# A change to a kernel

A Trainium2 kernel in raw Bass. Each change is traced through the code before it is run; then its result is given, and at the end why.

## The inputs

From the reference program:

~~~python
D_MODEL = 1024
BATCH = 1
SEQ = 256
DEPTH = 2
HEAD_DIM = 64
A_WIDTH = D_MODEL // 2
A_HEADS = A_WIDTH // HEAD_DIM
CHUNK = 128
B_WIDTH = D_MODEL // 2
CONV_WIDTH = 31
IN_WIDTH = 2 * A_WIDTH + 2 * B_WIDTH
ATTN_HEADS = D_MODEL // HEAD_DIM
DILATED_PATTERNS = ((128, 1), (512, 4), (2048, 16))
BLOCK = 128
ROPE_THETA = 10000.0
D_FF = 2816
FFN_CONV_WIDTH = 3
EPS = 1e-6
NEG = -1e30
DEPTH_2 = 1
N_BRANCH = 3
BRANCH_WIDTH = 512
SSM_HEADS = 8
SSM_HEAD_DIM = 64
SSM_INNER = 512
SSM_GROUPS = 2
SSM_STATE = 128
SSM_CONV = 4
SSD_CHUNK = 128
SSM_XBC = SSM_INNER + 2 * SSM_GROUPS * SSM_STATE
SB_HEADS = 4
SB_HEAD_DIM = 128
SB_INNER = 512
SB_BLOCK = 128
GDN_HEADS = 4
GDN_HEAD_DIM = 128
GDN_INNER = 512
GDN_CONV = 4
GDN_CHUNK = 64
MOE_GROUPS = 4
EXPERTS_PER_GROUP = 8
N_EXPERTS = 32
MOE_TOP_K = 2
EXPERT_FF = 512
MOE_BLOCK = 128
IN_SPLITS = (SSM_INNER, SSM_XBC, SSM_HEADS, 3 * SB_INNER, 3 * GDN_INNER, GDN_HEADS, GDN_HEADS, GDN_INNER, N_BRANCH * D_MODEL)
def setup_inputs(seed=0):
    out = dict(first_inputs(seed))
    for name, value in second_inputs(seed + 1).items():
        if name != "x":
            out[name + "_2"] = value
    return out
def setup_inputs(seed=0):
    import zlib
    import numpy as np
    out = dict(_drawn_inputs(seed))
    spreads = {}
    factors = {'even_b_in': 2.859,
     'even_v_ln_g': 6.631,
     'even_v_ln_b': 7.511,
     'even_b_s': 4.526,
     'even_conv_ln_g': 4.176,
     'even_conv_ln_b': 5.17,
     'odd_norm_g': 6.122,
     'ffn_norm_g': 2.906,
     'ffn_conv_b': 2.672,
     'norm_mix_2': 7.35,
     'norm_ffn_2': 6.083,
     'ssm_conv_b_2': 32.589,
     'ssm_d_2': 64.0,
     'ssm_norm_2': 29.573,
     'sb_q_norm_2': 8.0,
     'sb_k_norm_2': 8.0,
     'gdn_norm_2': 8.0,
     'b_group_2': 64.0,
     'b_router_2': 8.0}
    for name, (base, spread) in spreads.items():
        noise = np.random.default_rng([zlib.crc32(name.encode()), seed]).standard_normal(out[name].shape)
        drawn = base * np.exp(spread * noise) if base else spread * noise
        out[name] = jnp.asarray(drawn.astype(out[name].dtype))
    for name, factor in factors.items():
        out[name] = (out[name] * factor).astype(out[name].dtype)
    return out
~~~

## The kernel

This version passes the check below. Parts that the changes do not touch are left out, as marked.

~~~python
from contextlib import ExitStack
import numpy as np
import concourse.bass as bass
from concourse import mybir
F32 = mybir.dt.float32
F32R = mybir.dt.float32r
I32 = mybir.dt.int32
ALU = mybir.AluOpType
ACT = mybir.ActivationFunctionType
AX = mybir.AxisListType.X
ds = bass.ds
P = 128
T = 256
NT = T // P
D = 1024
KD = D // P
HALF = 512
KH = HALF // P
CONV = 31
FF = 2816
KF = FF // P
HEADS = 16
# ... lines 23 to 25 left out
RING = 4
# ... lines 27 to 38 left out
OUT1 = QKV1 + 3 * KD
# ... lines 40 to 45 left out
POOL_SLOT = 3
# ... lines 47 to 61 left out
def const_arrays():
# ... lines 63 to 68 left out
    swap = np.zeros((P, P), np.float32)
# ... lines 70 to 110 left out
class Arena:
    def __init__(self, tensor, size):
        self.t, self.at, self.size = tensor, 0, size
    def take(self, n):
        self.at += n
        assert self.at <= self.size, self.at
        return self.t[:, self.at - n:self.at]
def program(nc, A, out):
# ... lines 119 to 121 left out
    with ctx:
        def sb(name, shape, dt=F32):
            return ctx.enter_context(nc.sbuf_tensor(name, shape, dt))
        def sem(name):
            return ctx.enter_context(nc.semaphore(name))
# ... lines 127 to 136 left out
        mod = sb("mod", [P, 48])
        gains = sb("gains", [P, 2 * KD])
# ... lines 139 to 143 left out
        K, at = {}, 0
# ... lines 145 to 147 left out
        def col(name, i=0, n=1):
            a = cols[name][0] + i
            return colp[:, a:a + n]
        with ExitStack() as first_block:
            def sb1(name, shape, dt=F32, stack=first_block):
                return stack.enter_context(nc.sbuf_tensor(name, shape, dt))
            aring = sb1("aring", [P, ARING, 2 * D])
            w_hi, w_lo = sb1("w_hi", [P, RING, D], F32R), sb1("w_lo", [P, RING, D], F32R)
            r_hi, r_lo = sb1("r_hi", [P, KD, T], F32R), sb1("r_lo", [P, KD, T], F32R)
# ... lines 157 to 169 left out
        lin = [ctx.enter_context(nc.psum_tensor(f"lin{b}", [P, 512], F32)) for b in range(4)]
        stat = ctx.enter_context(nc.psum_tensor("stat", [P, 4, T], F32))
# ... lines 172 to 175 left out
        panel_done = sem("panel_done")
# ... lines 177 to 180 left out
        r_split = sem("r_split")
        bank_free = [sem(f"bank_free{b}") for b in range(4)]
# ... lines 183 to 190 left out
        r_hi_ready = sem("r_hi_ready")
        dve_step = sem("dve_step")
# ... lines 193 to 205 left out
        rot_ready = sem("rot_ready")
        qk_ready = sem("qk_ready")
        vt1_ready = sem("vt1_ready")
        vt1_copied = sem("vt1_copied")
# ... lines 210 to 215 left out
        pt_copied = sem("pt_copied")
        o_ready = sem("o_ready")
        o_copied = sem("o_copied")
        ada_loaded = [sem(f"ada_loaded{b}") for b in range(ARING)]
        ada_done = sem("ada_done")
        modrow_ready = sem("modrow_ready")
        mod_turned = sem("mod_turned")
        mod_read = sem("mod_read")
# ... lines 224 to 279 left out
        class Panels:
            def __init__(self, eng):
                self.eng, self.n, self.free = eng, 0, [0] * 4
            def done(self, j=0, it=None, per=RING):
                self.eng.wait_ge(panel_done, self.n + j + 1 if it is None else it * per + (self.n + j + 1))
                return (self.n + j) % RING
            def taken(self, j, it=None, per=1):
                b = (self.n + j) % RING
                v = self.free[b] + j // RING + 1
                self.eng.wait_ge(bank_free[b], v if it is None else it * per + v)
            def advance(self, k):
                for _ in range(k):
                    self.free[self.n % RING] += 1
                    self.n += 1
# ... lines 294 to 296 left out
            def settled(self):
                for b in range(4):
                    self.eng.wait_ge(bank_free[b], self.free[b])
# ... lines 300 to 310 left out
        xc0 = a.take(KH * T).rearrange("p (k t) -> p k t", k=KH)
        vt0 = a.take(NT * HALF).rearrange("p (c f) -> p c f", c=NT)
        ws0 = a.take(8 * P).rearrange("p (h t) -> p h t", h=8)
        wsm0 = a.take(8 * P).rearrange("p (h t) -> p h t", h=8)
        bs0 = a.take(4 * P).rearrange("p (j t) -> p j t", j=4)
        a = Arena(mixers_t, MIXERS)
        qk1 = a.take(16 * T).rearrange("p (k t) -> p k t", k=16)
        qs1 = a.take(2 * T).rearrange("p (k t) -> p k t", k=2)
        rc1 = a.take(2 * T).rearrange("p (k t) -> p k t", k=2)
        v1 = a.take(8 * T).rearrange("p (k t) -> p k t", k=8)
        vt1 = a.take(NT * D).rearrange("p (c f) -> p c f", c=NT)
        SC = 3 * P
        s1 = a.take(4 * SC).rearrange("p (b s) -> p b s", b=4)
        p1 = a.take(4 * SC).rearrange("p (b s) -> p b s", b=4)
        pt1 = a.take(4 * SC).rearrange("p (b s) -> p b s", b=4)
        mx1 = a.take(2 * HEADS)
        l1 = a.take(2 * HEADS)
        r1 = a.take(2 * HEADS)
        block = ctx.enter_context(nc.Block())
        def statbank(n):
            return stat[:, 2 * (n % 2):2 * (n % 2) + 2, :].rearrange("p a t -> p (a t)")
        def mixbank(n):
# ... lines 333 to 338 stand in the diff
        def _(sp):
            seen = Seen()
            n_panels = [0]
            panels_seen = Panels(sp)
            def load_panel(j=None, it=None, per=RING):
# ... lines 344 to 347 left out
                elif it is not None:
                    sp.wait_ge(panel_done, it * per + (n - RING + 1))
                elif n >= RING:
                    sp.wait_ge(panel_done, n - RING + 1)
# ... lines 352 to 436 left out
            for half in range(2):
                sp.wait_ge(ev("x_out"), 4 * half + 4)
                sp.dma_start(out[:, 4 * half:4 * half + 4, :], x[:, 4 * half:4 * half + 4, :]).then_inc(stored, 16)
            sp.wait_ge(stored, 32)
        @block.tensor
        def _(pe):
# ... lines 443 to 449 left out
            def bank(b, it=None, per=1, later=0):
                v = panels.free[b] + later
                if it is not None:
                    pe.wait_ge(bank_free[b], it * per + v)
                elif v:
                    pe.wait_ge(bank_free[b], v)
# ... lines 456 to 464 left out
            def split_linear(b, first=False):
# ... lines 466 to 470 left out
                mm.then_inc(panel_done, 1)
            def product(b, rhs, k=KD, first=False):
# ... lines 473 to 477 left out
                mm.then_inc(panel_done, 1)
            def linear(rhs, count, k=KD, first=False):
                for m in range(count):
                    b = split_panel() if rhs is None else panel()
                    bank(b)
                    if rhs is None:
                        split_linear(b, first and m == 0)
                    else:
                        product(b, rhs, k, first and m == 0)
                    panels.advance(1)
# ... lines 488 to 497 left out
            def project(rhs):
                for m in range(KD):
                    linear(rhs, 1)
# ... lines 501 to 504 left out
            def sums(src, groups, k):
# ... lines 506 to 508 left out
                for g in range(groups):
                    for i in range(k):
                        mm = pe.matmul(stat[:, g, :], K["ones"], src[:, g * k + i, :], start=i == 0, stop=i == k - 1,
                                       skip_group_check=True)
                mm.then_inc(sums_ready, 1)
                seen(ln_done)
            def mean(src, dst):
# ... lines 516 to 522 stand in the diff
                    split_linear(b, first=j == 0)
                with pe.Fori(1, KF // 2) as it:
                    for j in range(4):
                        b = split_panel(j, it)
                        bank(b, it)
                        split_linear(b)
# ... lines 529 to 536 stand in the diff
                        mm = split_matmul(downbank(m // 2)[:, (m % 2) * T:(m % 2 + 1) * T], (b, slice(m * P, (m + 1) * P)),
                                          parts, first and m % 2 == 0, last)
                    mm.then_inc(panel_done, 1)
                for k in (0, 1):
                    pe.wait_ge(act_tile, base + k + 1)
                    down(split_panel(k), slice(k, k + 1), k == 0, False)
                with pe.Fori(0, 4) as it:
# ... lines 544 to 553 stand in the diff
                pe.wait_ge(act_tile, base + KF)
                ends = [(split_panel(k), [t[:, k, :] for t in (hid_hi, hid_lo)]) for k in (KF - 2, KF - 1)]
                for pair in range(4):
                    for n, (b, parts) in enumerate(ends):
                        for m in (2 * pair, 2 * pair + 1):
                            mm = split_matmul(downbank(pair)[:, (m % 2) * T:(m % 2 + 1) * T], (b, slice(m * P, (m + 1) * P)),
                                              parts, False, n == 1)
                        if pair == 3:
                            mm.then_inc(panel_done, 1)
# ... lines 563 to 569 left out
            def modulation(bank, first, count):
                for a in range(first, first + count):
                    k = a % KD
                    pe.wait_ge(ada_loaded[a % ARING], 16 * (a // ARING + 1))
                    for q in range(4):
                        mm = pe.matmul(bank[32 * q:32 * q + 32, :], c_act[:, k:k + 1].to_broadcast([P, 32]),
                                       aring[:, a % ARING, q * 512:(q + 1) * 512], start=k == 0, stop=k == KD - 1,
                                       skip_group_check=True)
                    mm.then_inc(ada_done, 1)
            def modulation_columns(bank, chunk):
                pe.wait_ge(modrow_ready, chunk + 1)
                for i in range(4):
                    mm = pe.matmul(bank[:, 4 * i:4 * i + 4], modrow[:, chunk % 2, i * P:(i + 1) * P], K["ident"][:, 0:P:32],
                                   start=True, stop=True, skip_group_check=True)
                mm.then_inc(mod_turned, 1)
# ... lines 585 to 594 left out
            v_taken = list(panels.free)
            linear(h, 1)
            for b in range(4):
                pe.wait_ge(bank_free[b], v_taken[b])
# ... lines 599 to 603 left out
            modulation(statbank(1), 4, 1)
            panels.settled()
            pe.wait_ge(conv_step, CONV * KH)
            mean(cv0, lin[3][:, 0:T])
            for j in range(KH):
                pe.wait_ge(v_normed, j + 1)
                for c in range(NT):
                    mm = pe.transpose(mixbank(c)[:, j * P:(j + 1) * P], v0[:, j, c * P:(c + 1) * P], K["ident"])
                    if j == KH - 1:
                        mm.then_inc(vt_ready, 1)
            modulation(statbank(1), 5, 1)
            sums(sq[:, KH:2 * KH, :], 1, KH)
# ... lines 616 to 620 left out
                                   skip_group_check=True)
            mm.then_inc(mixed_ready, 1)
            modulation(statbank(1), 6, 2)
            pe.wait_ge(ya_ready, 1)
            modulation(mixbank(1), 8, 3)
# ... lines 626 to 659 stand in the diff
                    q, k = qk1[o:o + 64, i // 2, :], qk1[o:o + 64, 8 + i // 2, :]
# ... lines 661 to 692 stand in the diff
            for c in range(NT):
                for i in range(KD):
                    if c == 0:
                        pe.wait_ge(h_ready, seen(h_ready))
                    mm = pe.matmul(mixbank(0)[:, c * 16:(c + 1) * 16], h[:, i, c * P:(c + 1) * P], wsmall[:, i, 0:16],
                                   start=i == 0, stop=i == KD - 1, skip_group_check=True)
            mm.then_inc(ev("small_ready"), 1)
            linear(h, 8)
# ... lines 701 to 706 left out
            linear(h, 16)
# ... lines 708 to 713 left out
            def turned(dst, pairs, event):
# ... lines 715 to 717 left out
            def branch_panels(i, first, last):
                for j in range(first, last):
# ... lines 720 to 723 left out
                    else:
# ... lines 725 to 729 left out
                        mm.then_inc(panel_done, 1)
# ... lines 731 to 745 left out
            spread(stat, lambda i, c: adt[:, c, 4 + i:5 + i], K["upto"]).then_inc(ev("m_rows_ready"), 1)
# ... lines 747 to 781 left out
            spread(stat, lambda i, c: beta[:, c, i:i + 1], K["ident"]).then_inc(ev("g_beta_ready"), 1)
# ... lines 783 to 943 left out
            def moe_step(it, s):
# ... lines 945 to 968 left out
                mm.then_inc(M["D"], 1)
# ... lines 970 to 995 left out
        def _(act):
# ... lines 997 to 1002 left out
            def split_hi(upto):
                for n in range(next_split[0], upto):
                    next_split[0] = n + 1
                    if is_split(n):
                        act.wait_ge(panel_loaded[n % RING], 16 * (n // RING + 1))
                        act.wait_ge(panel_done, n - RING + 1)
                        act.activation(w_hi[:, n % RING, :], ring[:, n % RING, :], ACT.Copy).then_inc(w_hi_ready, 1)
            def split_hi_loop(n, it):
                act.wait_ge(panel_loaded[n % RING], it * 16 + 16 * (n // RING + 1))
                act.wait_ge(panel_done, it * RING + (n - RING + 1))
                act.activation(w_hi[:, n % RING, :], ring[:, n % RING, :], ACT.Copy).then_inc(w_hi_ready, 1)
            def round_rows():
                for k in range(KD):
                    act.wait_ge(h_whole, seen(h_whole))
                    act.activation(r_hi[:, k, :], h[:, k, :], ACT.Copy).then_inc(r_hi_ready, 1)
            def stream_norm(first=False, down=False, rows=True):
                for m in range(0, KD, 2 if down else 1):
                    if down:
                        act.wait_ge(bank_free[m // 2], panels.free[m // 2] + 1)
# ... lines 1022 to 1042 left out
            def take(dst, func=ACT.Copy, **kw):
                b = panels.done()
                act.activation(dst, lin[b][:, 0:T], func, **kw).then_inc(bank_free[b], 1)
                panels.advance(1)
                if panels.n > OUT0:
                    split_hi(panels.n + RING)
            def tap0(dst, b, w, bias):
                act.activation(dst, lin[b][:, 0:T], ACT.Identity, bias=bias, scale=w).then_inc(tap0_done, 1)
            def ffn(l, first=None):
                if first is not None:
                    first()
                w2 = cols["ffn_cw"][0] + (l * 3 + 2) * 2 * KF
                cb = cols["ffn_cb"][0] + l * 2 * KF
                act.activation(sgf[:, 0, 0:1], K["one"], ACT.Silu)
                with act.Fori(0, KF // 2) as it:
                    for j in range(4):
                        if j % 2 == 0:
                            act.wait_ge(act_tile, it * 2 + (1 + l * KF + j // 2))
                        b = panels.done(j, it)
                        tile = j // 2 + KF * (j % 2)
                        tap0(ub[:, j, :], b, colp[:, ds(it * 2 + (w2 + tile), 1)], colp[:, ds(it * 2 + (cb + tile), 1)])
                        if j % 2 == 1:
                            panels.taken(j - 1, it)
                            act.activation(sgf[:, j // 2, :], ub[:, j - 1, :], ACT.Silu).then_inc(silu_done, 1)
                        split_hi_loop(panels.n + j + RING, it)
                panels.advance(2 * KF)
                for n in range(4, 6):
                    split_hi_loop(panels.n + n, 0)
                with act.Fori(0, 4) as it:
                    for j in range(4):
                        split_hi_loop(panels.n + 6 + j, it)
                next_split[0] = panels.n + KF
                split_hi(min(panels.n + KF + 2, BLOCK2))
            act.wait_ge(consts_loaded, 48)
            stream_norm(first=True, rows=False)
            act.activation(c_act[:, :], col("c", 0, KD), ACT.Silu).then_inc(silu_done, 1)
# ... lines 1079 to 1085 left out
            def modulation_row(bank, chunk):
                act.wait_ge(ada_done, 8 * (chunk + 1))
                if chunk == 2:
                    act.wait_ge(mod_turned, 1)
                act.activation(modrow[:, chunk % 2, :], bank, ACT.Copy).then_inc(modrow_ready, 1)
            def squares(k, n):
                act.wait_ge(centred, n)
                act.activation(sq[:, k:k + KH, :], (xc0, sg0)[n - 1], ACT.Square).then_inc(sq_ready, 1)
# ... lines 1094 to 1098 left out
            split_hi(OUT0 + 2)
            gelu_u(3)
            for j in range(KH):
                act.wait_ge(v_scaled, j + 1)
                act.activation(v0[:, j, :], v0[:, j, :], ACT.Identity, bias=col("vln_b", j)).then_inc(v_normed, 1)
            squares(KH, 2)
            norm_rest(1, HALF, 1)
            split_hi(OUT0 + 4)
            act.wait_ge(ya_ready, 1)
            act.activation(r_hi[:, 0:KH, :], cat[:, 0:KH, :], ACT.Copy).then_inc(yb_ready, 1)
            act.wait_ge(yb_normed, 1)
            for j in range(KH):
                act.activation(cat[:, KH + j, :], cv0[:, j, :], ACT.Silu, bias=col("cln_b", j)).then_inc(act_step, 1)
                act.wait_ge(act_step, seen(act_step))
                act.activation(r_hi[:, KH + j, :], cat[:, KH + j, :], ACT.Copy).then_inc(yb_ready, 1)
            modulation_row(statbank(1), 0)
# ... lines 1115 to 1128 stand in the diff
                    for c, (a0, a1) in enumerate(((0, P), (P, 3 * P))):
                        ins = act.activation(p1[:, i % 4, a0:a1], s1[:, i % 4, a0:a1], ACT.Exp,
                                             bias=mx1[:, 2 * i + c:2 * i + c + 1], accum_out=l1[:, 2 * i + c:2 * i + c + 1])
                    ins.then_inc(exp_ready, 1)
                if i >= 2:
                    g = i - 2
# ... lines 1135 to 1143 stand in the diff
            ffn(1)
            def step(ins):
                ins.then_inc(act_step, 1)
                act.wait_ge(act_step, seen(act_step))
            def conv_tiles(dst, count, w, bias, done):
                for n in range(count + 1):
                    if n < count:
                        tap0(dst[:, n, :], panels.done(n), w(n), bias(n))
                    if n:
                        panels.taken(n - 1)
                        ins = act.activation(dst[:, n - 1, :], dst[:, n - 1, :], ACT.Silu)
                ins.then_inc(done, 1)
                panels.advance(count)
# ... lines 1157 to 1160 left out
            norm_rest(1, D)
            def shifted(half):
                for k in range(KD):
                    act.wait_ge(ev("h_scaled"), half * KD + k + 1)
                    act.activation(h[:, k, :], h[:, k, :], ACT.Identity, bias=mod[:, 3 * half * KD + k:3 * half * KD + k + 1])\
# ... lines 1166 to 1182 left out
            def gates(i, first, last):
                if i != BRANCHES[0] and first == 0:
                    act.wait_ge(gated, 8 * BRANCHES.index(i))
                for j in range(first, last):
                    if j % 3:
                        b = panels.done()
                        act.activation(gates8[:, 2 * (j // 3) + j % 3 - 1, :], lin[b][:, 0:T], ACT.Tanh, scale=0.5)\
                            .then_inc(bank_free[b], 1)
# ... lines 1191 to 1218 left out
            for n in range(1, 6):
                act.wait_ge(ev("g_w_ready"), n)
                act.activation(g_w, mixp[:, :, :], ACT.Copy).then_inc(ev("g_w_copied"), 1)
                gates(0, 3 + n, 4 + n)
            act.wait_ge(ev("g_solved"), 2)
            act.activation(g_w, mixp[:, :, :], ACT.Copy).then_inc(ev("g_wt_copied"), 1)
# ... lines 1225 to 1249 left out
            for g in range(4):
                act.wait_ge(ev("ht_turned"), g + 1)
                act.activation(h_tm_hi[:, g // 2, (g % 2) * 512:(g % 2 + 1) * 512], turn_bank(g), ACT.Copy).then_inc(ev("ht_hi"), 1)
# ... lines 1253 to 1262 left out
            def moe_step(it, s):
# ... lines 1264 to 1269 left out
                act.activation(e_yb, statbank(1), ACT.Copy).then_inc(M["yb"], 1)
# ... lines 1271 to 1279 left out
        def _(pool):
            for n in range(OUT0, OUT0 + RING):
                pool.wait_ge(w_hi_ready, splits_before(n) + 1)
                pool.tensor_tensor(w_lo[:, n % RING, :], ring[:, n % RING, :], w_hi[:, n % RING, :].bitcast(F32),
                                   ALU.subtract).then_inc(w_split_pool, 1)
            first = OUT0 + RING + (POOL_SLOT - OUT0) % RING
            with pool.Fori(0, (BLOCK2 - first + RING - 1) // RING) as it:
                pool.wait_ge(w_hi_ready, it * RING + (splits_before(first) + 1))
                pool.tensor_tensor(w_lo[:, POOL_SLOT, :], ring[:, POOL_SLOT, :], w_hi[:, POOL_SLOT, :].bitcast(F32),
                                   ALU.subtract).then_inc(w_split_pool, 1)
        @block.vector
        def _(dve):
            seen = Seen()
            panels = Panels(dve)
            def link(ins):
                ins.then_inc(dve_step, 1)
                dve.wait_ge(dve_step, seen(dve_step))
            next_split = [OUT0]
            def split_lo(upto):
                for n in range(next_split[0], upto):
                    next_split[0] = n + 1
                    if is_split(n):
                        split_lo_loop(n)
# ... lines 1303 to 1309 left out
            def split_stream(gain):
                dve.wait_ge(rs_ready, seen(rs_ready))
                for k in range(KD + 2):
# ... lines 1313 to 1315 left out
                    if k >= 2:
                        dve.wait_ge(r_hi_ready, seen(r_hi_ready))
                        dve.tensor_tensor(r_lo[:, k - 2, :], h[:, k - 2, :], r_hi[:, k - 2, :].bitcast(F32), ALU.subtract)\
                            .then_inc(h_ready, 1)
            def split_rows(tiles, src):
                link(dve.tensor_copy(r_hi[:, tiles, :], src))
                return dve.tensor_tensor(r_lo[:, tiles, :], src, r_hi[:, tiles, :].bitcast(F32), ALU.subtract)
# ... lines 1323 to 1326 left out
            def residual(count, gate=None):
                for m in range(count):
# ... lines 1329 to 1333 left out
                    ins.then_inc(bank_free[b], 1)
# ... lines 1335 to 1337 left out
            def ffn(l):
# ... lines 1339 to 1341 left out
                first = cols["ffn_cw"][0] + l * 3 * 2 * KF
# ... lines 1343 to 1353 left out
                with dve.Fori(0, KF // 2) as it:
                    step = base
                    for j in range(4):
# ... lines 1357 to 1359 left out
                        dve.scalar_tensor_tensor(ub[:, j, 1:T], lin[b][:, 0:T - 1], colp[:, ds(it * 2 + (tile + 2 * KF), 1)],
                                                 ub[:, j, 1:T], ALU.mult, ALU.add).then_inc(dve_step, 1)
# ... lines 1362 to 1368 left out
                        dve.scalar_tensor_tensor(ub[:, j, 2:T], lin[b][:, 0:T - 2], colp[:, ds(it * 2 + tile, 1)],
                                                 ub[:, j, 2:T], ALU.mult, ALU.add).then_inc(bank_free[b], 1)
                        if j == 2:
                            hidden_lo(it, 0, step)
                        if j % 2 == 1:
                            dve.wait_ge(silu_done, it * 2 + (1 + l * KF + j // 2 + 1))
                            panels.taken(j, it)
# ... lines 1376 to 1381 left out
                panels.advance(2 * KF)
                for n in range(4, 6):
                    split_lo_loop(panels.n + n)
                with dve.Fori(0, 4) as it:
                    for j in range(4):
                        split_lo_loop(panels.n + 6 + j, it)
                next_split[0] = panels.n + KF
                split_lo(min(panels.n + KF + 2, BLOCK2))
# ... lines 1390 to 1395 stand in the diff
                    else:
                        dve.wait_ge(panel_done, panels.n + KF)
                    dve.tensor_tensor(x[:, 2 * b:2 * b + 2, :], x[:, 2 * b:2 * b + 2, :],
                                      downbank(b).rearrange("p (m t) -> p m t", m=2), ALU.add).then_inc(bank_free[b], 1)
                panels.advance_down()
            def modulations(bank, chunk):
                dve.wait_ge(mod_turned, chunk + 1)
                out, bias = (ap.rearrange("p (j i) -> p i j", j=4) for ap in (mod[:, 16 * chunk:16 * chunk + 16],
                                                                            col("b_ada", 16 * chunk, 16)))
                dve.tensor_tensor(out, bank[:, 0:16].rearrange("p (i j) -> p i j", i=4), bias, ALU.add).then_inc(mod_read, 1)
            for half in range(2):
                dve.memset(hc0[:, 2 * half:2 * half + 2, 0:PADC], 0.0).then_inc(act_tile, 1)
            dve.wait_ge(act_tile, 2)
            dve.wait_ge(consts_loaded, 48)
            scale_stream(lambda k: col("even_norm", k), h_ready)
            taps, last = [0] * KH, [0] * KH
            def gate_tile(j):
                panels.taken(0)
                b = panels.done(1)
                dve.scalar_tensor_tensor(hc0[:, j, PADC:], lin[b][:, 0:T], col("b_in", 8 + j), sg0[:, j, :], ALU.add, ALU.mult)\
                    .then_inc(bank_free[b], 1)
                panels.advance(2)
                dve.wait_ge(bank_free[b], panels.free[b])
            def convolve(tiles, rounds):
                for _ in range(rounds):
                    for j in tiles:
# ... lines 1422 to 1424 left out
                        else:
                            dve.wait_ge(conv_step, last[j])
# ... lines 1427 to 1429 left out
            def centre(dst, src, mean, n):
                dve.wait_ge(mean_ready, n)
                dve.tensor_tensor(dst, src, mean.unsqueeze(1).broadcast_to([P, KH, T]), ALU.subtract).then_inc(centred, 1)
# ... lines 1433 to 1453 left out
            dve.wait_ge(conv_step, CONV * KH)
# ... lines 1455 to 1459 left out
            panels.settled()
            for c in range(NT):
                s = slice(c * P, (c + 1) * P)
                ins = dve.tensor_tensor(xc0[:, :, s], mixp[:, :, s], bs0, ALU.add)
            link(ins)
            dve.tensor_tensor(cat[:, 0:KH, :], xc0, u0, ALU.mult).then_inc(ya_ready, 1)
            dve.wait_ge(rs_ready, seen(rs_ready))
            for j in range(KH):
                ins = dve.scalar_tensor_tensor(cv0[:, j, :], sg0[:, j, :], col("cln_g", j), rs[:, 1, :], ALU.mult, ALU.mult)
            ins.then_inc(yb_normed, 1)
            for j in range(1 + KH):
                tiles = slice(0, KH) if j == 0 else slice(KH + j - 1, KH + j)
                dve.wait_ge(yb_ready, j + 1)
                dve.tensor_tensor(r_lo[:, tiles, :], cat[:, tiles, :], r_hi[:, tiles, :].bitcast(F32), ALU.subtract)\
                    .then_inc(r_split, 1)
            residual(8)
            ffn(0)
# ... lines 1477 to 1501 stand in the diff
                    dve.scalar_tensor_tensor(s1[:, i % 4, :], mixbank(i)[:, 0:SC], HD ** -0.5, bias, ALU.mult, ALU.add)\
                        .then_inc(scores_read, 1)
                    dve.wait_ge(scores_read, i + 1)
                    for c, (a0, a1) in enumerate(((0, P), (P, 3 * P))):
                        ins = dve.tensor_reduce(mx1[:, 2 * i + c:2 * i + c + 1], s1[:, i % 4, a0:a1], AX, ALU.max, negate=True)
                    ins.then_inc(max_ready, 1)
                if 1 <= i <= HEADS:
                    g = i - 1
                    dve.wait_ge(exp_ready, g + 1)
                    link(dve.reciprocal(r1[:, 2 * g:2 * g + 2], l1[:, 2 * g:2 * g + 2]))
                    for c, (a0, a1) in enumerate(((0, P), (P, 3 * P))):
                        ins = dve.tensor_scalar(p1[:, g % 4, a0:a1], p1[:, g % 4, a0:a1], r1[:, 2 * g + c:2 * g + c + 1],
                                                None, ALU.mult)
                    ins.then_inc(probs_ready, 1)
# ... lines 1516 to 1530 stand in the diff
            dve.wait_ge(rs_ready, seen(rs_ready))
            for k in range(KD):
                dve.scalar_tensor_tensor(x[:, k, :], x[:, k, :], col("final_norm", k), rs[:, 0, :], ALU.mult, ALU.mult)\
                    .then_inc(ev("x_final"), 1)
            dve.wait_ge(ev("x_final"), KD)
            def modulated(half):
                scale_stream(lambda k: gains[:, half * KD + k:half * KD + k + 1], ev("h_scaled"))
            def conv_tiles(dst, count, tap_w, taps):
                for n in range(count):
                    b = (panels.n + n) % 4
                    dve.wait_ge(tap0_done, convs[0] + n + 1)
                    for s in range(1, taps):
                        ins = dve.scalar_tensor_tensor(dst[:, n, s:T], lin[b][:, 0:T - s], tap_w(taps - 1 - s, n),
                                                       dst[:, n, s:T], ALU.mult, ALU.add)
                        if s < taps - 1:
                            link(ins)
                        else:
                            ins.then_inc(bank_free[b], 1)
                convs[0] += count
                panels.advance(count)
            modulated(0)
# ... lines 1552 to 1567 left out
            dve.tensor_tensor(gdif, cums[:, :, 12:16], cums[:, :, 8:12], ALU.subtract).then_inc(ev("cums_copied"), 1)
# ... lines 1569 to 1574 left out
            def gate_branch(i, pair):
                b = panels.done(0)
                for m in range(2):
# ... lines 1578 to 1588 left out
                    else:
                        ins.then_inc(bank_free[b], 1)
# ... lines 1591 to 1599 left out
            dve.tensor_copy(m_g, statbank(1).rearrange("p (g t) -> p g t", g=2)).then_inc(ev("m_g_copied"), 1)
# ... lines 1601 to 1657 left out
            dve.tensor_tensor(g_kb, gq[:, 4:8, :], stat[:, :, :], ALU.mult).then_inc(ev("g_kb_ready"), 1)
# ... lines 1659 to 1680 left out
            link(dve.tensor_tensor(flat(g_dt), masks("ident"), flat(g_dt), ALU.subtract))
# ... lines 1682 to 1684 left out
            dve.tensor_tensor(flat(g_d), masks("ident"), flat(g_d), ALU.subtract).then_inc(ev("g_d_ready"), 1)
            dve.wait_ge(ev("g_d_ready"), 1)
            gate_branch(0, 0)
            for n in range(1, 6):
# ... lines 1689 to 1691 left out
                if n < 5:
# ... lines 1693 to 1695 left out
                    dve.tensor_tensor(g_d, g_d, mixp[:, :, :], ALU.subtract).then_inc(ev("g_d_ready"), 1)
                    dve.wait_ge(ev("g_d_ready"), n + 1)
                else:
                    dve.tensor_tensor(g_dt, g_dt, stat[:, :, :], ALU.subtract).then_inc(ev("g_dt_final"), 1)
            gate_branch(0, 2)
            dve.wait_ge(ev("g_solved"), 1)
            dve.tensor_copy(g_kb, stat[:, :, :]).then_inc(ev("g_u_copied"), 1)
# ... lines 1703 to 1726 left out
            dve.tensor_copy(ybr[:, 8:12, :], stat[:, :, :]).then_inc(ev("g_o_read"), 1)
# ... lines 1728 to 1762 left out
            dve.tensor_copy(ybr[:, 4:8, :], stat[:, :, :]).then_inc(ev("yb2_done"), 1)
# ... lines 1764 to 1797 left out
            dve.tensor_tensor(r_ge, groups, wide(r_best, EG), ALU.subtract).then_inc(ev("route_in"), 1)
# ... lines 1799 to 1813 left out
            dve.tensor_tensor(r_e2, r_m2, r_m1, ALU.subtract).then_inc(ev("top_in"), 1)
            dve.tensor_tensor(assign, r_oh1, r_oh2, ALU.add).then_inc(ev("assigned"), 1)
# ... lines 1816 to 1852 left out
            def moe_step(it, s):
# ... lines 1854 to 1858 left out
                dve.wait_ge(M["D"], it * 8 + (s + 1))
# ... lines 1860 to 1873 left out
def kernel(**inputs):
# ... lines 1875 to 1878 left out
    def tiles(v):
        return _np.asarray(v).reshape(-1, P).T
    g = {k: _np.asarray(v) for k, v in inputs.items()}
    source = {
# ... lines 1883 to 1885 left out
        "final_norm": g["final_norm_g"], "c": g["c_2"], "b_ada": g["b_ada_2"], "norm_mix": g["norm_mix_2"],
        "norm_ffn": g["norm_ffn_2"], "ssm_cw": g["ssm_conv_w_2"], "ssm_cb": g["ssm_conv_b_2"], "ssm_norm": g["ssm_norm_2"],
        "ssm_d": _np.repeat(g["ssm_d_2"], HD), "sb_qn": g["sb_q_norm_2"], "sb_kn": g["sb_k_norm_2"],
        "gdn_cw": g["gdn_conv_w_2"], "gdn_norm": g["gdn_norm_2"],
    }
    def columns(w):
        n = w.shape[1] // P
        return w.reshape(KD, P, n, P).transpose(2, 1, 0, 3).reshape(n, P, D)
    def ffn(l):
        up = columns(g["ffn_w_up"][l]).reshape(2, KF, P, D).transpose(1, 0, 2, 3).reshape(2 * KF, P, D)
        return [up, g["ffn_w_down"][l].reshape(KF, P, D)]
    even, w_in = columns(g["even_w_in"][0]), g["w_in_2"][0]
    ada = _np.ascontiguousarray(g["w_ada_2"][0].reshape(KD, P, 3, 2 * D).transpose(2, 0, 1, 3).reshape(ADA, P, 2 * D))
# ... lines 1899 to 1905 stand in the diff
        branch = g["w_branch_2"][0][i].reshape(KH, P, 4, T).transpose(2, 1, 0, 3).reshape(4, 1, P, D)
        pairs = gates[i * KD:(i + 1) * KD].reshape(4, 2, P, D)
        stream.append(_np.concatenate([branch, pairs], axis=1).reshape(12, P, D))
    stream.append(columns(g["w_out_2"][0]))
    panels = _np.ascontiguousarray(_np.concatenate(stream, axis=0))
    experts = _np.ascontiguousarray(_np.stack([
        g["w_gate_2"][0].reshape(E, KD, P, HALF).transpose(0, 2, 1, 3).reshape(E, P, KD * HALF),
        g["w_up_2"][0].reshape(E, KD, P, HALF).transpose(0, 2, 1, 3).reshape(E, P, KD * HALF),
        g["w_down_2"][0].reshape(E, KH, P, D).transpose(0, 2, 1, 3).reshape(E, P, KH * D)], axis=1))
    layout, _ = col_layout()
    arrays = {
        "cols": _np.ascontiguousarray(_np.concatenate([tiles(source[k]) for k in layout], axis=1)),
        "x": _np.ascontiguousarray(g["x"][0].T.reshape(KD, P, T).transpose(1, 0, 2)),
        "consts": _np.concatenate(list(const_arrays().values()), axis=1),
        "rows": _np.concatenate([v.reshape(-1) for v in (
            g["b_group_2"], g["b_router_2"], g["ssm_dt_bias_2"], g["gdn_dt_bias_2"], g["ssm_a_log_2"],
            g["gdn_a_log_2"])]),
        "even_w_s": _np.ascontiguousarray(g["even_w_s"][0].transpose(2, 0, 1)),
        "w_small": _np.ascontiguousarray(_np.concatenate(
            [g["w_in_2"][0][:, DT0:DT0 + 8], g["w_in_2"][0][:, GAB0:GAB0 + 8], g["w_group_2"][0], g["w_router_2"][0]],
            axis=1).reshape(KD, P, 52).transpose(1, 0, 2)),
# ... lines 1927 to 1936 left out
~~~

## The check

Each version is built for the chip and then run in the instruction-level simulator with its race detector on. The run must end, and the outputs must be finite and agree with the reference within bounds. A version can fail by a data race, a semaphore race, a deadlock, NaN or inf, wrong values, a read of memory that it has not written, or a refusal by the build. The simulator fills memory that was never written with NaN and refuses most reads of bytes that still belong to an earlier tile.

## Change 1, to the kernel above

~~~diff
--- before.py
+++ after.py
@@ -333,6 +333,10 @@
             return mixp[:, 2 * (n % 2):2 * (n % 2) + 2, :].rearrange("p a t -> p (a t)")
         def turn_bank(g):
             return statbank(g - 1) if g in (1, 2) else mixbank(1)
+        def swapped(b):
+            return lin[b][:, T:2 * T]
+        def headbank(j):
+            return stat[:, 2 + j % 2, :]
         def downbank(n):
             return statbank(n) if n < 2 else mixbank(n)
         @block.sync
@@ -516,7 +520,7 @@
                 for i in range(KH):
                     mm = pe.matmul(dst, K["mean512"], src[:, i, :], start=i == 0, stop=i == KH - 1)
                 mm.then_inc(mean_ready, 1)
-            def ffn(modulated=False):
+            def ffn(chunks):
                 for j in range(4):
                     b = split_panel(j)
                     bank(b)
@@ -529,8 +533,7 @@
                 panels.advance(2 * KF)
                 base = seen.now(act_tile)
                 seen(act_tile, KF)
-                if modulated:
-                    pe.wait_ge(modrow_ready, 2)
+                pe.wait_ge(modrow_ready, chunks[-1] + 1)
                 def down(b, k, first, last):
                     parts = [t[:, k, :].rearrange("p k t -> p (k t)") for t in (hid_hi, hid_lo)]
                     for m in range(KD):
@@ -544,10 +547,9 @@
                     for j in range(4):
                         pe.wait_ge(act_tile, it * 4 + (base + j + 3))
                         down(split_panel(j + 2, it), ds(it * 4 + (j + 2), 1), False, False)
-                if modulated:
-                    for chunk in range(2):
-                        pe.wait_ge(bank_free[chunk], panels.free[chunk])
-                        modulation_columns(lin[chunk], chunk)
+                for chunk in chunks:
+                    pe.wait_ge(bank_free[chunk], panels.free[chunk])
+                    modulation_columns(lin[chunk], chunk)
                 for k in range(18, KF - 2):
                     pe.wait_ge(act_tile, base + k + 1)
                     down(split_panel(k), slice(k, k + 1), False, False)
@@ -626,34 +628,31 @@
             pe.wait_ge(r_split, 1 + KH)
             project(None)
             modulation(mixbank(1), 11, 5)
-            ffn(True)
-            def swap_halves(n):
-                b = (qk_first + n) % 4
-                pe.wait_ge(bank_free[b], panels.free[b])
-                if n >= 2:
-                    pe.wait_ge(qk_ready, n - 1)
-                pe.matmul(stat[:, 2 * (n % 2), :], K["swap"], qs1[:, n % 2, :], start=True, stop=True)\
+            ffn((0, 1))
+            linear(None, KD, first=True)
+            v_taken, qk_first = list(panels.free), panels.n
+            def qk_panel(m):
+                if m >= 4:
+                    pe.wait_ge(qk_ready, m - 3)
+                linear(None, 1)
+            def swap_halves(m):
+                b = (qk_first + m) % 4
+                pe.wait_ge(bank_free[b], v_taken[b] + m // 4 + 1)
+                pe.matmul(swapped(b), K["swap"], qs1[:, m % 2, :], start=True, stop=True, skip_group_check=True)\
                     .then_inc(rot_ready, 1)
-            qk_first = panels.n
-            for n in range(16):
-                linear(None, 1, first=n == 0)
-                if n:
-                    swap_halves(n - 1)
-            linear(None, 1)
-            swap_halves(15)
-            linear(None, 7)
-            panels.settled()
-            for g in range(4):
+            def turn_values(g):
+                for b in range(4):
+                    pe.wait_ge(bank_free[b], v_taken[b])
                 if g >= 2:
                     pe.wait_ge(vt1_copied, g - 1)
                 for i in range(4):
                     mm = pe.transpose(mixbank(g)[:, i * P:(i + 1) * P],
                                       v1[:, (g % 2) * 4 + i, (g // 2) * P:(g // 2 + 1) * P], K["ident"])
                 mm.then_inc(vt1_ready, 1)
-            pe.wait_ge(vt1_copied, 4)
-            pe.wait_ge(qk_ready, 16)
-            for i in range(HEADS + 3):
-                if i < HEADS:
+            def head(i):
+                if 0 <= i < HEADS:
+                    pe.wait_ge(qk_ready, 2 * (i // 2) + 2)
+                    pe.wait_ge(vt1_copied, 4)
                     if i >= 2:
                         pe.wait_ge(scores_read, i - 1)
                     o = 64 * (i % 2)
@@ -661,32 +660,51 @@
                     pe.matmul(mixbank(i)[:, 0:P], q[:, 0:P], k[:, 0:P], start=True, stop=True, skip_group_check=True)
                     pe.matmul(mixbank(i)[:, P:3 * P], q[:, P:T], k, start=True, stop=True, skip_group_check=True)\
                         .then_inc(scores_ready, 1)
-                if i < HEADS and i % 2 == 1:
-                    modulation(lin[2], 16 + i // 2, 1)
                 if 2 <= i <= HEADS + 1:
                     g = i - 2
                     pe.wait_ge(probs_ready, g + 1)
-                    if g >= 2:
-                        pe.wait_ge(pt_copied, g - 1)
+                    if g:
+                        pe.wait_ge(pt_copied, g)
                     for c in range(3):
-                        mm = pe.transpose(statbank(g)[:, c * P:(c + 1) * P], p1[:, g % 4, c * P:(c + 1) * P], K["ident"])
+                        mm = pe.transpose(statbank(0)[:, c * P:(c + 1) * P], p1[:, g % 4, c * P:(c + 1) * P], K["ident"])
                     mm.then_inc(pt_ready, 1)
                 if i >= 3:
                     g = i - 3
                     pe.wait_ge(pt_copied, g + 1)
-                    if g >= 4 and g % 2 == 0:
-                        pe.wait_ge(o_copied, g // 2 - 1)
-                    o = lin[(g // 2) % 2][64 * (g % 2):64 * (g % 2) + 64, :]
+                    if g >= 2 and g % 2 == 0:
+                        pe.wait_ge(o_copied, g // 2)
+                    o = headbank(g // 2)[64 * (g % 2):64 * (g % 2) + 64, :]
                     v = [vt1[:, c, g * HD:(g + 1) * HD] for c in range(NT)]
                     pe.matmul(o[:, 0:P], v[0], pt1[:, g % 4, 0:P], start=True, stop=True, skip_group_check=True)
                     pe.matmul(o[:, P:T], v[0], pt1[:, g % 4, P:2 * P], start=True, stop=False, skip_group_check=True)
                     pe.matmul(o[:, P:T], v[1], pt1[:, g % 4, 2 * P:3 * P], start=False, stop=True, skip_group_check=True)\
                         .then_inc(o_ready, 1)
+            for n in range(8):
+                qk_panel(2 * n)
+                if n:
+                    swap_halves(2 * n - 1)
+                    head(2 * n - 3)
+                else:
+                    turn_values(0)
+                    turn_values(1)
+                qk_panel(2 * n + 1)
+                swap_halves(2 * n)
+                if n:
+                    head(2 * n - 2)
+                else:
+                    turn_values(2)
+                    turn_values(3)
+            swap_halves(15)
+            pe.wait_ge(qk_ready, 15)
+            panels.settled()
+            for i in range(13, HEADS + 3):
+                head(i)
+                modulation(lin[2], 16 + (i - 13), 1)
+            modulation(lin[2], 22, 2)
             pe.wait_ge(o_copied, 8)
-            modulation_columns(lin[2], 2)
-            pe.wait_ge(mod_read, 3)
+            pe.wait_ge(modrow_ready, 3)
             project(None)
-            ffn()
+            ffn((2,))
             for m in range(KD):
                 stream_sum([m])
             pe.wait_ge(extra_loaded, 80)
@@ -1115,14 +1133,14 @@
             stream_norm()
             ffn(0, lambda: modulation_row(mixbank(1), 1))
             stream_norm(down=True)
-            for n in range(16):
-                if n >= 2:
-                    act.wait_ge(qk_ready, n - 1)
-                take(qs1[:, n % 2, :])
             for n in range(8):
                 take(v1[:, n, :])
-            for i in range(HEADS + 2):
-                if i < HEADS:
+            def take_qk(m):
+                if m >= 2:
+                    act.wait_ge(qk_ready, m - 1)
+                take(qs1[:, m % 2, :])
+            def head(i):
+                if 0 <= i < HEADS:
                     act.wait_ge(max_ready, i + 1)
                     if i >= 4:
                         act.wait_ge(pt_ready, i - 3)
@@ -1135,9 +1153,16 @@
                     act.wait_ge(pt_ready, g + 1)
                     if g >= 4:
                         act.wait_ge(o_ready, g - 3)
-                    act.activation(pt1[:, g % 4, :], statbank(g)[:, 0:SC], ACT.Copy).then_inc(pt_copied, 1)
-                    if i == HEADS:
-                        split_hi(OUT1 + 1)
+                    act.activation(pt1[:, g % 4, :], statbank(0)[:, 0:SC], ACT.Copy).then_inc(pt_copied, 1)
+            for n in range(8):
+                take_qk(2 * n)
+                if n:
+                    head(2 * n - 3)
+                take_qk(2 * n + 1)
+                if n:
+                    head(2 * n - 2)
+            for i in range(13, HEADS + 2):
+                head(i)
             split_hi(OUT1 + 4)
             modulation_row(lin[2][:, :], 2)
             stream_norm()
@@ -1390,6 +1415,13 @@
                 if l == 0:
                     modulations(lin[0], 0)
                     modulations(lin[1], 1)
+                else:
+                    modulations(lin[2], 2)
+                    dve.wait_ge(mod_read, 3)
+                    for half, name in ((0, "norm_mix"), (1, "norm_ffn")):
+                        link(dve.scalar_tensor_tensor(gains[:, half * KD:(half + 1) * KD],
+                                                      mod[:, (3 * half + 1) * KD:(3 * half + 2) * KD], 1.0, col(name, 0, KD),
+                                                      ALU.add, ALU.mult))
                 for b in range(4):
                     if b < 3:
                         dve.wait_ge(down_ready, 3 * l + b + 1)
@@ -1477,25 +1509,22 @@
             panels.settled()
             split_stream(lambda k: col("odd_norm", k))
             split_lo(panels.n + 4)
-            for n in range(16):
-                panels.taken(0)
-                panels.advance(1)
-                link(dve.tensor_tensor(rc1[:, 0, :], qs1[:, n % 2, :], K["cos"], ALU.mult))
-                dve.wait_ge(rot_ready, n + 1)
-                link(dve.tensor_tensor(rc1[:, 1, :], stat[:, 2 * (n % 2), :], K["sin"], ALU.mult))
-                dve.tensor_tensor(qk1[:, n, :], rc1[:, 0, :], rc1[:, 1, :], ALU.add).then_inc(qk_ready, 1)
-                dve.wait_ge(qk_ready, n + 1)
-                split_lo(panels.n + 4)
-            panels.advance(8)
-            split_lo(panels.n)
-            for g in range(4):
-                dve.wait_ge(vt1_ready, g + 1)
-                dve.tensor_copy(vt1[:, g // 2, (g % 2) * 512:(g % 2 + 1) * 512], mixbank(g)).then_inc(vt1_copied, 1)
+            panels.advance(KD)
+            qk_first = panels.n
             a0 = list(K).index("bias00")
             bias_at = sum(v.shape[1] for v in list(consts.values())[:a0])
             bias = cst[:, bias_at:bias_at + SC]
-            for i in range(HEADS + 3):
-                if i < HEADS:
+            def rotate(m):
+                panels.taken(0)
+                panels.advance(1)
+                link(dve.tensor_tensor(rc1[:, 0, :], qs1[:, m % 2, :], K["cos"], ALU.mult))
+                dve.wait_ge(rot_ready, m + 1)
+                link(dve.tensor_tensor(rc1[:, 1, :], swapped((qk_first + m) % 4), K["sin"], ALU.mult))
+                dve.tensor_tensor(qk1[:, 8 * (m % 2) + m // 2, :], rc1[:, 0, :], rc1[:, 1, :], ALU.add).then_inc(qk_ready, 1)
+                dve.wait_ge(qk_ready, m + 1)
+                split_lo(panels.n + 4)
+            def head(i):
+                if 0 <= i < HEADS:
                     dve.wait_ge(scores_ready, i + 1)
                     if i >= 4:
                         dve.wait_ge(exp_ready, i - 3)
@@ -1516,15 +1545,23 @@
                 if i >= 4 and i % 2 == 0:
                     j = (i - 4) // 2
                     dve.wait_ge(o_ready, 2 * j + 2)
-                    split_rows(j, lin[j % 2][:, 0:T]).then_inc(o_copied, 1)
-                if i == HEADS + 1:
-                    split_lo(OUT1 + 1)
+                    split_rows(j, headbank(j)).then_inc(o_copied, 1)
+            split_lo(qk_first + 4)
+            for n in range(8):
+                if n:
+                    rotate(2 * n - 1)
+                    head(2 * n - 3)
+                else:
+                    for g in range(4):
+                        dve.wait_ge(vt1_ready, g + 1)
+                        dve.tensor_copy(vt1[:, g // 2, (g % 2) * 512:(g % 2 + 1) * 512], mixbank(g)).then_inc(vt1_copied, 1)
+                rotate(2 * n)
+                if n:
+                    head(2 * n - 2)
+            rotate(15)
+            for i in range(13, HEADS + 3):
+                head(i)
             split_lo(OUT1 + 4)
-            modulations(lin[2], 2)
-            dve.wait_ge(mod_read, 3)
-            for half, name in ((0, "norm_mix"), (1, "norm_ffn")):
-                link(dve.scalar_tensor_tensor(gains[:, half * KD:(half + 1) * KD], mod[:, (3 * half + 1) * KD:(3 * half + 2) * KD],
-                                              1.0, col(name, 0, KD), ALU.add, ALU.mult))
             residual(8)
             ffn(1)
             panels.settled()
@@ -1899,7 +1936,9 @@
     gates = columns(w_in[:, BR0:])
     order = [even[12:16], even[8:12]]
     stream = [_np.stack(order, axis=1).reshape(8, P, D), even[4:8], even[0:4], columns(g["even_w_out"][0])]
-    stream += ffn(0) + [columns(g["odd_w_qkv"][0]), columns(g["odd_w_o"][0])] + ffn(1)
+    qkv = columns(g["odd_w_qkv"][0])
+    pairs = _np.stack([qkv[0:KD], qkv[KD:2 * KD]], axis=1)
+    stream += ffn(0) + [qkv[2 * KD:], pairs.reshape(2 * KD, P, D), columns(g["odd_w_o"][0])] + ffn(1)
     for first, end in ((XBC0, DT0), (Z0, XBC0), (GQ0, GAB0), (SB0, GQ0), (GG0, BR0)):
         stream.append(columns(w_in[:, first:end]))
     for i in (0, 2, 1):
~~~

### Trace

1. The hunks, in order.
- Helpers: `swapped(b)` is columns 256..511 of `lin[b]`. `headbank(j)` is `stat[:, 2 + j % 2, :]`, half of the second `stat` bank.
- PE `ffn(chunks)`: waits `modrow_ready` at 2 or 3, and turns chunks (0,1) or (2,) through `lin[chunk]`.
- PE attention: V panels come first, then q/k panels in pairs with swaps, turned values and `head(i)` between them. It touches `qk_ready`, `rot_ready`, `bank_free`, `vt1_*`, `pt_*` and `o_*`. Modulations 16..23 move to the tail.
- ACT: V takes first, then `take_qk` and `head` interleaved; P tiles are read from `statbank(0)`.
- DVE `ffn`: chunk 2 and `gains` move here.
- DVE attention: `rotate(m)`, `head(i)`, `split_rows(j, headbank(j))`, with `r_hi`/`r_lo` as destination.
- Host: V first, then (q,k) pairs.

2. Panel order. The stream holds 8+4+4+8 = 24 panels, then 66 for `ffn(0)`, so QKV starts at 90, q/k at 98 and OUT1 at 114. With `stack([q, k], axis=1)`, even m is q tile m//2 and odd m is k tile m//2. `qk1[:, 8 * (m % 2) + m // 2, :]` puts q in 0..7 and k in 8..15, as `head` reads them. `qk_ready >= 2 * (i // 2) + 2` covers both. This closes.

3. Can `swapped(b)` collide with the panel in the same bank? Panel m uses bank (98+m)%4. `swap_halves(m)` waits `bank_free[b] >= v_taken[b] + m // 4 + 1`, so ACT has read the panel: for m=0, one more than after V; for m=15, bank 1, four more. For m up to 11 the next writer of that bank is `qk_panel(m+4)`, which waits `qk_ready >= m+1`, meaning `rotate(m)` has read the swap. Each product is complete before the swap's `start=True` clears bits in that bank, so no partial sum is lost. For these m this closes on the `m - 3` wait.

4. `qs1` slots: `take_qk(m)` waits `qk_ready >= m-1`, so `rotate(m-2)` is done, and that had waited for `rot_ready`. Closed.

5. Banks of the heads. Transposes use only `statbank(0)`; `if g: pe.wait_ge(pt_copied, g)` makes ACT finish all earlier tiles. Outputs share the second bank; for g even and at least 2, `o_copied >= g // 2` makes DVE finish every earlier pair. At g=2 this is 1 and at g=14 it is 7. The accumulation on `o[:, P:T]` has its two matmuls adjacent. No bank conflict.

6. Do the interleaved queues cycle? In trip n=1, PE `swap_halves(2)` needs `take_qk(2)`, which needs `qk_ready` 1 from `rotate(0)`, run in DVE trip 0. In trip n=3, DVE `head(3)` needs `exp_ready` 3 from ACT `head(2)` of trip 2, and `head(4)` needs `o_ready` 2 from PE `head(4)`, which needs `pt_copied` 2 from ACT `head(3)`. After the last trip, `swap_halves(15)` needs `take_qk(15)`, which needs `rotate(13)`, early in DVE trip 7. These waits have no cycle. Where SP places the late ada loads is left out, so nothing rests on it.

7. Chunk 2. `modulation(lin[2], ...)` starts after `settled` and `qk_ready >= 15`; bank 2 held m=12 last, and m=15 is in bank 1. The next write of `lin[2]` is OUT1's first panel, after `modrow_ready >= 3`. Slot `chunk % 2` = 0 of `modrow` keeps chunk 2 until `ffn((2,))` turns it. DVE waits `mod_turned` 3, then `mod_read` 3, before `gains`. Closed.

8. What do the q/k panels read as moving operand? `linear(None, 1)` goes through `split_linear(b)`. The body is left out, but `rhs is None` selects the split rows. `round_rows` writes `r_hi[:, k, :]` and `split_stream` writes `r_lo` from the normalised `h` for this projection. `project(None)` after attention takes the same path with the attention output, and `split_rows` is what supplies that: `link(dve.tensor_copy(r_hi[:, tiles, :], src))`, then `r_lo[:, tiles, :]`. So one pair of buffers carries both the input of the q/k panels and the attention output.

9. Was the overwrite formerly after the last reader? Before the change all 24 panels and `panels.settled()` preceded the first head on PE, so `o_ready` implied that every QKV product had finished. Now `head` lies between panels, and that order must be looked for again.

10. DVE trip n=3 ends with `head(4)`: j=0, `dve.wait_ge(o_ready, 2)`, then `split_rows(0, headbank(0))` writes `r_hi[:, 0, :]` and `r_lo[:, 0, :]`. PE trip 3 is panel 6, swap 5, `head(3)`, panel 7, swap 6, `head(4)`; the last gives `o_ready` 2. PE then goes at once to trip 4, `qk_panel(8)`. Its wait is `qk_ready >= 5`, met by `rotate(4)` in DVE trip 2. Its weight split, panel 106, was also made in `rotate(4)` by `split_lo(panels.n + 4)`. Its bank wait needs `take_qk(4)`, long past. None of these waits on `o_copied` or on the `dve_step` of `split_rows`.

11. So `qk_panel(8)` reads all eight tiles of `r_hi`/`r_lo` while DVE may write tile 0. PE's first wait on `o_copied` is in `head(5)` (g=2, value 1), after panel 8 and its swap 7. On the other side, `o_ready` 2 was raised before panel 8, so it does not hold the write back until that read ends. Nothing orders the two in either direction.

12. Does a later panel escape? `qk_panel(9)` follows the `o_copied >= 1` wait, so it certainly reads tile 0 holding heads 0 and 1 instead of the normalised stream. `head(6)` replaces tile 1 before panel 11, and so on. The k half of pair 4 and later q/k panels would be wrong even on a favourable schedule.

13. Weighing. Bank use, swap slots, pair layout and the moved modulation close. The fault is the reuse of `r_hi`/`r_lo` by `split_rows` while q/k panels 8..15 still need the old rows. The first meeting is the unordered DVE write of tile 0 against PE's reads for panel 8, which a race detector would report before the wrong numbers of panel 9 onward reach the output. The forecast is a data race in SBUF, with wrong values as the fallback.

Verdict before the run: it fails with a data race (chance of passing: 4 in 100).

### Result

The version failed with a data race.

~~~text
RaceCondition: Single-core race (core 0)
WRITE(r_hi) without proper synchronization with prior op READ(r_hi) which is PE instruction #2475, but this WRITE is only synchronized with PE instructions through #2472.
Prior Instruction I-2507 :  PE Matmult out=[dt.float32@lin2_set:[[512, 128], [1, 256]]] in=[dt.float32r@r_hi_set:[[2048, 128], [1, 256]], dt.float32r@w_lo_set+2048:[[4096, 128], [1, 128]]] start_tensor_calc=False stop_tensor_calc=False tile_size=(128, 128) tile_position=(0, 0) 
Current Instruction I-10353 : DVE TensorCopy wait:S[o_ready]>=2 out=[dt.float32r@r_hi_set:[[2048, 128], [1, 256]]] in=[dt.float32@stat_set+512:[[1024, 128], [1, 256]]]  update:S[dve_step]++1
~~~

## Trying a fix

Steps 10 and 11 found it. `lin2` is bank (98 + 8) % 4 and `w_lo_set+2048` is slot 106 % 4: panel 8's tile 0 read against `split_rows(0, ...)`. The first four output tiles need a home outside `r_hi`/`r_lo`; `v1` is free after `vt1_ready` 4.

~~~diff
--- before.py
+++ after.py
@@ -1546,5 +1546,10 @@
                     j = (i - 4) // 2
                     dve.wait_ge(o_ready, 2 * j + 2)
-                    split_rows(j, headbank(j)).then_inc(o_copied, 1)
+                    if j < 4:
+                        dve.tensor_copy(v1[:, j, :], headbank(j)).then_inc(o_copied, 1)
+                    else:
+                        dve.wait_ge(o_copied, j)
+                        split_rows(j - 4, v1[:, j - 4, :])
+                        split_rows(j, headbank(j)).then_inc(o_copied, 1)
             split_lo(qk_first + 4)
             for n in range(8):
~~~

The first `split_rows` now has j = 4 and follows `o_ready` 10, raised in PE `head(12)` after `qk_panel(15)`, so every q/k read precedes it. `o_copied` still counts eight, and its last increment follows all splits in DVE order. `v1` needs no new space, and `wait_ge(o_copied, j)` orders its reads after its writes. The remaining risk is a fault hidden behind the race, likely in the left-out ada loads on SP, whose modulations moved to the tail. Chance of passing: 80 in 100.

The patched version passed the check.

The run confirms that `v1` can hold output tiles 0 to 3 until they are split, in DVE's `head(12)`, `head(14)`, `head(16)` and `head(18)` in turn, and it met no hidden fault; the guess about the left-out ada loads did not come true. The patched version was not run on a chip. The patch cures the fault and keeps heads between panels. It gives up splitting tiles 0 to 3 as they arrive: each is copied first and split four pairs later.

## Why change 1 failed

The rule that decides is that a write must be ordered behind every earlier reader of its bytes; it comes from the message. Before the change, running all 24 panels and PE's `panels.settled()` before the first head protected `r_hi` and `r_lo`.

A chip would be harmed too (not run). The Trainium skill's architecture page calls unsynchronised concurrent access a real hazard, and the code settles it further: `head(5)` makes PE wait `o_copied` 1, so `qk_panel(9)` reads attention output on every schedule.

The trace in hindsight. The forecast before the run of change 1 was right. Steps 10 and 11 decided it, and the message confirms the missing order that step 11 names: the write is not ordered behind panel 8's read. The failing run ended at the race, so it does not test step 6's claim of no cycle; the patched version keeps those waits and ran to the end, the late ada loads that step 6 left open included. Step 12's second fault, wrong rows from panel 9 on, is not shown by a run of the failing version. The patched version does not have it, since tiles 0 to 3 go to `v1` and the first write of `r_hi` waits for `o_ready` 10, which PE raises after `qk_panel(15)`.

To carry over. When consumer work is moved between the products of an earlier projection, check every buffer it writes against the operands of the products still to come. A semaphore raised before such a product says nothing about its reads.
